# A change to a kernel

A Trainium2 kernel in raw Bass. Each change is traced through the code before it is run; then its result is given, and at the end why.

## The inputs

From the reference program:

~~~python
D_MODEL = 1024
BATCH = 1
SEQ = 1024
DEPTH = 2
DEC_BATCH = 8
DEC_SEQ = 1
PAST_LEN = 1024
PAGE_SIZE = 128
N_A = DEPTH // 2
N_B = DEPTH - N_A
M_HEADS = 4
M_DK = 128
M_DV = 256
M_CHUNK = 64
M_IN = 2 * M_HEADS * M_DK + 2 * M_HEADS * M_DV + 2 * M_HEADS
D_FF = 2816
CONV_W = 3
MLA_HEADS = 16
Q_LORA = 384
KV_LORA = 256
QK_NOPE = 64
QK_ROPE = 32
V_HEAD = 64
ROPE_THETA = 10000.0
Q_BLOCK = 128
ATT_SCALE = (QK_NOPE + QK_ROPE) ** -0.5
EPS = 1e-6
kernel_name = 'yoco_mlstm_mla_convffn_adaln_step'
~~~

The reference program's inputs, by name, type and shape:

~~~text
x_prompt: float32 [1, 1024, 1024]
x_sample: float32 [8, 1, 1024]
state_mlstm_C: float32 [1, 8, 4, 128, 256]
state_mlstm_n: float32 [1, 8, 4, 128]
state_mlstm_m: float32 [1, 8, 4]
state_conv: float32 [2, 8, 2, 2816]
cache_ckv: float32 [80, 128, 256]
cache_kpe: float32 [80, 128, 32]
page_table: int32 [8, 8]
c_prompt: float32 [1, 1024]
c_sample: float32 [8, 1024]
g_norm1: float32 [2, 1024]
g_norm2: float32 [2, 1024]
w_ada: float32 [2, 1024, 6144]
b_ada: float32 [2, 6144]
w_up: float32 [2, 1024, 5632]
w_conv: float32 [2, 3, 2816]
b_conv: float32 [2, 2816]
w_down: float32 [2, 2816, 1024]
w_m_in: float32 [1, 1024, 3080]
b_m_gates: float32 [1, 8]
g_m_head: float32 [1, 4, 256]
w_m_out: float32 [1, 1024, 1024]
g_kv_in: float32 [1024]
w_ada_kv: float32 [1024, 2048]
b_ada_kv: float32 [2048]
w_dkv: float32 [1024, 288]
g_kv: float32 [256]
w_uk: float32 [256, 16, 64]
w_uv: float32 [256, 16, 64]
w_dq: float32 [1, 1024, 384]
g_q: float32 [1, 384]
w_uq: float32 [1, 384, 1536]
w_o: float32 [1, 1024, 1024]
g_final: float32 [1024]
~~~

## The kernel

This version passes the check below. Parts that the changes do not touch are left out, as marked.

~~~python
from contextlib import ExitStack, contextmanager
import concourse.bass as bass
from concourse import mybir
F32 = mybir.dt.float32
F32R = mybir.dt.float32r
I32 = mybir.dt.int32
ALU = mybir.AluOpType
ACT = mybir.ActivationFunctionType
AX = mybir.AxisListType
P = 128
D = 1024
KT = D // P
SEQ = 1024
NS = 8
NT = SEQ + NS
# ... lines 16 to 18 left out
DV = 256
NCK = SEQ // P
NF = 2816 // P
EPS = 1e-6
MH = 16
KVL = 256
ATT_SCALE = float(64 + 32) ** -0.5
SH1, SC1, GT1, SH2, SC2, GT2 = 0, 8, 16, 24, 32, 40
MODL = 48
SHKV, SCKV = 96, 104
NMOD = 112
# ... lines 30 to 36 left out
U_DQ = U_DKV + 3
U_PAIR = U_DQ + 3
UPP = 6
U_FF1 = U_PAIR + 4 * UPP
# ... lines 41 to 43 left out
T_HEAD, TPH = 3, 22
# ... lines 45 to 47 left out
FF_FILLS = 4 + 10 * TPF + 8
T_N2 = T_FF0 + FF_FILLS
T_DKV = T_N2 + 1
# ... lines 51 to 64 stand in the diff
    def done(self, ins):
        ins.then_inc(self.sem, 1)
        self.k += 1
    def sync(self):
        at = self.base + self.k
        self.eng.wait_ge(self.sem, at if self.i is None else self.i * self.per + at)
    def link(self, ins):
        self.done(ins)
        self.sync()
    @contextmanager
    def loop(self, start, end, per):
        self.base += self.k - start * per
        self.k, self.per = 0, per
        with self.eng.Fori(start, end) as i:
            self.i = i
            yield i
            assert self.k == per, (self.k, per)
        self.base += end * per
        self.k, self.i = 0, None
# ... lines 84 to 86 left out
def program(nc, t, ctx):
    def sem(name):
        return ctx.enter_context(nc.semaphore(name))
    ps = ctx.enter_context(nc.psum_tensor("ps", [P, 8, 512], F32))
# ... lines 91 to 94 left out
    def flat(T, n, off=0):
        o = 1536 * (T % 2) + off
        return psf[:, o:o + n]
    START, LIMIT = 16512, 229344
    class Region:
        def __init__(self, at):
            self.at = at
        def __call__(self, name, shape, dt=F32):
            n = 4
            for d in shape[1:]:
                n *= d
            n = (n + 31) // 32 * 32
            out = nc.alloc_sbuf_tensor_at(name, shape, dt, offset=self.at)
            self.at += n
            assert self.at <= LIMIT, (name, self.at, LIMIT)
            return out
    R = Region(START)
    x = R("x", [P, KT, NT])
    raw = [R(f"w_raw{j}", [P, KT, P]) for j in range(2)]
    hi = [R(f"w_hi{j}", [P, KT, P], F32R) for j in range(2)]
    lo = [R(f"w_lo{j}", [P, KT, P], F32R) for j in range(2)]
    araw = [R(f"ada_raw{j}", [P, KT, P]) for j in range(2)]
    mod = R("mod", [P, NMOD, NC9])
# ... lines 118 to 122 left out
    ident = R("ident", [P, P])
# ... lines 124 to 128 left out
    R = Region(BASE)
# ... lines 130 to 133 left out
    dm, p_ = R("decay", [P, NCK, P]), R("p_m", [P, SEQ])
    wk, qw = R("wk", [P, NCK, P]), R("qw", [P, SEQ])
    R.at = o_pair
# ... lines 137 to 159 left out
    Q = Region(o_pair)
    g_, li, lf, m_ = (Q(n, [HEADS, NT]) for n in ("gate_g", "gate_li", "gate_lf", "gate_m"))
    Q = Region(o_hs)
    t3 = Q("gate_cols", [96, SEQ])
    rows = Q("gate_rows", [HEADS, 3, NT])
    Q = Region(o_bc + 4128)
    b_ = Q("gate_b", [HEADS, NT])
    Q = Region(o_bc + 8256)
    reset = Q("gate_reset", [HEADS, SEQ])
    nb = lambda t_, k, n=SEQ: t_[:, k * n:(k + 1) * n]
    M = dict(hnh=hnh_m, hnl=hnl_m, qT=nbuf_m[:, 0:NT], kT=nbuf_m[:, NT:2 * NT],
# ... lines 171 to 177 left out
             act_per=22, dve_per=PER["dve_m"])
# ... lines 179 to 182 left out
    R = Region(LIMIT - 2 * 4 * KT * P)
    hi.append(R("w_hi2", [P, KT, P], F32R))
    lo.append(R("w_lo2", [P, KT, P], F32R))
    R = Region(o_va)
# ... lines 187 to 189 left out
    TOP = LIMIT - 2 * 4 * KT * P
    ada_rows.append(Region(TOP - 4096)("ada_rows_f", [NC9, 2, 512]))
    def ffn_buffers(n):
        R = Region(BASE)
# ... lines 194 to 211 left out
    R = Region(BASE)
    B1 = dict(F0, sq=R("norm_squares_f0", [P, 2, SEQ]), acc=R("norm_sum_f0", [P, NT]))
    R = Region(BASE)
    L = {}
    L["ckh"], L["ckl"] = R("ck_head", [P, 2, NT], F32R), R("ck_rest", [P, 2, NT], F32R)
    L["cos"], L["sin"] = R("cos", [P, NT]), R("sin", [P, NT])
    o_kpr = R.at
    L["kpr"] = R("k_rot", [P, NT])
    L["cks"], L["kps"] = R("ck_samples", [P, 2, NS]), R("k_rot_samples", [32, NS])
    qsn, qsp = R("q_samples", [64, MH, NS]), R("q_rot_samples", [32, MH, NS])
# ... lines 222 to 229 left out
    assert R.at <= TOP, (R.at, TOP)
# ... lines 231 to 233 left out
    BL = dict(hnh=hn_L[0], hnl=hn_L[1], acc=acc_l, rstd=rstd_l,
              sq=nbuf_l[:, 0:2048].rearrange("p (j n) -> p j n", j=2),
              xr=nbuf_l[:, 0:2048].rearrange("p (j n) -> p j n", j=2),
              hf=nbuf_l[:, 2048:4096].rearrange("p (j n) -> p j n", j=2))
    R = Region(o_L)
    sq_l = R("norm_squares_l", [P, 2, SEQ])
# ... lines 240 to 257 stand in the diff
    E = Region(BASE)
    sum_f1 = E("norm_sum_f1", [P, NT])
    early = [(E(f"pages_ckv{j}", [P, NCK, KVL]), E(f"pages_kpe{j}", [P, NCK, 32])) for j in range(2)]
    Z["pt"] = E("pages", [1, NS * NCK], I32)
    assert E.at <= o_kpr
# ... lines 263 to 265 left out
    Q = Region(o_L)
    Z["cT"] = [R("keys_c0", [P, 2, SEQ + 1]), Q("keys_c1", [P, 2, SEQ + 1])]
    Z["kT"] = [R("keys_rot0", [32, SEQ + 1]), Q("keys_rot1", [32, SEQ + 1])]
    Z["pr"] = [R("probs0", [MH, SEQ + 1]), Q("probs1", [MH, SEQ + 1])]
# ... lines 270 to 276 left out
    B3 = dict(F1, sq=Q("norm_squares_f1", [P, 2, SEQ]), acc=sum_f1)
# ... lines 278 to 291 left out
    w_split = sem("w_split")
# ... lines 293 to 299 left out
    full = sem("full")
# ... lines 301 to 307 left out
    x_done = sem("x_done")
# ... lines 309 to 339 left out
    latent_out = sem("latent_out")
    q_ready = sem("q_ready")
    nm_ready = sem("nm_ready")
# ... lines 343 to 348 stand in the diff
    z_pe = sem("z_pe")
    z_dve = sem("z_dve")
    z_qb = sem("z_qb")
# ... lines 352 to 360 left out
    free = [sem("free0"), sem("free1")]
    pt_full = [sem("pt_full0"), sem("pt_full1")]
    pt_copied = [sem("pt_copied0"), sem("pt_copied1")]
    kv_loaded = [sem(f"kv_loaded{j}") for j in range(4)]
    A = Steps(nc.scalar, act_step)
    def fl(eng, T, i=0, tper=0):
        eng.wait_ge(full, T + 1 + i * tper)
    def ev(eng, T, i=0, tper=0):
        eng.wait_ge(free[T % 2], T // 2 + 1 + i * (tper // 2))
# ... lines 370 to 379 stand in the diff
        pool, s = nc.gpsimd, ring(u + per)
        pool.wait_ge(w_loaded[u % 2], (u // 2 + 1) * 16 + i * (per // 2 * 16))
        if free_fill is not None:
            fl(pool, free_fill, i, tper)
        pool.tensor_tensor(hi[s][:, 0:n, :], raw[u % 2][:, 0:n, :],
                           ones[:, :].unsqueeze(1).to_broadcast([P, n, P]), ALU.mult).then_inc(w_head, 1)
        pool.wait_ge(w_head, u + 1 + i * per)
        pool.tensor_tensor(lo[s][:, 0:n, :], raw[u % 2][:, 0:n, :], hi[s][:, 0:n, :].bitcast(F32),
                           ALU.subtract).then_inc(w_split, 1)
    def ring(u):
        if u < U_FF0:
            return [0, 1, 0, 1, 0, 0, 1, 0, 3][0 if u == U_GATES else 1 + (u - U_HEAD) % UPH]
        return (u - U_FF0) % 3
    def load_ada(u, i=0, per=0):
        if not (isinstance(i, int) and u + i * per < 2):
            nc.sync.wait_ge(a_used, u - 1 + i * per)
        at = u + i * per
        nc.sync.dma_start(araw[u % 2][:, :, :], t["ada_units"][bass.ds(at, 1)]
                          .rearrange("a p k c -> p (a k) c")).then_inc(a_loaded[u % 2], 16)
    def pe_ada_units(g, parts, bank, i=0, per=0, before=None):
        pe = nc.tensor
        if 0 in parts and before is not None:
            pe.wait_ge(a_free, before + i * per)
        for a in parts:
            pe.wait_ge(a_loaded[a % 2], (2 * g + a // 2 + 1) * 16 + i * (per * 32))
# ... lines 405 to 419 left out
    def dve_ada(g, bank, i=0, per=0):
        dve = nc.vector
        dve.wait_ge(a_turned, g + 1 + i * per)
        at = 4 * g + i * (4 * per)
# ... lines 424 to 427 left out
    def products(out, wh, wl, xh, xl, cols, first, last):
        for p_, (w, v) in enumerate(((wh, xh), (wh, xl), (wl, xh))):
            for c, (a, b) in enumerate(cols):
                mm = nc.tensor.matmul(out(c), w, v[:, a:b], start=(first and p_ == 0),
                                      stop=(last and p_ == 2))
        return mm
    THIRDS = [(c * CH, (c + 1) * CH) for c in range(3)]
    def pe_up(u, i, per, T, tper, xh, xl, wait_k=None):
# ... lines 436 to 438 left out
        for kt in range(KT):
# ... lines 440 to 444 left out
    def pe_down(us, i, per, T, tper, tiles, tile_ready=None):
# ... lines 446 to 471 left out
    def act_squares(n, x_final, B):
        act = nc.scalar
        for k in range(KT):
            x_final(k)
            used = 6 * n + (0 if k < 2 else max(1, k - 2))
            if used:
                act.wait_ge(sq_used, used)
            act.activation(B["sq"][:, k % 2, :], x[:, k, 0:SEQ], ACT.Square).then_inc(sq_ready, 1)
        x_final(KT)
        act.activation(nsm[:, :, :], x[:, :, SEQ:NT], ACT.Square).then_inc(sq_ready, 1)
# ... lines 482 to 513 left out
        A.link(act.activation(dst, flat(T, NT), ACT.Ln, scale=1.0 / width, bias=eps[:, 0:1]))
        act.activation(dst, dst, ACT.Exp, scale=-0.5).then_inc(free[T % 2], 1)
    def dve_norm_out(n, T, gain, scale_tile, shift_tile, B, S, used=None, keep=False):
# ... lines 517 to 545 left out
    def act_norm_out(n, shift_tile, B, used=None):
# ... lines 547 to 582 left out
    def pool_ffn(U, T, last):
        fills = ff_units()
        for k in range(4):
            split_unit(U + k, 0, 0, last if k < 3 else T, 0)
        with nc.gpsimd.Fori(1, 11) as i:
            for k in range(6):
                split_unit(U + 4 + k - 6, i, 6, T + fills[4 + k - 3] - 12, 12)
        for k in range(2):
            split_unit(U + 64 + k, 0, 0, T + 9 * 12 + fills[4 + k + 3], 0)
# ... lines 592 to 673 left out
        per = 2 + 14 + 1
# ... lines 675 to 704 left out
        sp = nc.sync
# ... lines 706 to 757 left out
        used = [T_HEAD + f for f in (12 - TPH, -1, 0, 1, 3, 2, 10, 9)]
# ... lines 759 to 830 left out
        qT, kT, vT, va, p_, wk, qw, ca, hs = (M[n] for n in ("qT", "kT", "vT", "va", "p", "wk", "qw", "caug", "hs"))
# ... lines 832 to 905 left out
    def act_mlstm(M):
        act = nc.scalar
        act_rows(M)
        with A.loop(0, HEADS, M["act_per"]) as h:
# ... lines 910 to 921 left out
            for c in range(NCK):
                ins = act.activation(M["wk"][:, c, :], flat(T(4), P, c * P), ACT.Copy,
                                     scale=M["colh"][:, 1, c:c + 1])
# ... lines 925 to 929 left out
            for b in range(NS):
                ins = act.activation(M["cs"][:, b, :], M["cs"][:, b, :], ACT.Copy,
                                     scale=M["bc"][:, 1, SEQ + b:SEQ + b + 1])
# ... lines 933 to 938 left out
            for c in range(NCK):
# ... lines 940 to 943 left out
                A.link(act.activation(M["hs"][:, c, 0:DV], flat(T(9), DV, 512 * (c % 2)), ACT.Square,
                                      accum_out=M["hv"][:, 0, c:c + 1]))
# ... lines 946 to 956 left out
    def dve_mlstm(S, M):
# ... lines 958 to 960 left out
        with S.loop(0, HEADS, M["dve_per"]) as h:
# ... lines 962 to 967 left out
            for c in range(NCK):
                ins = dve.scalar_tensor_tensor(M["dm"][:, c, :], bc[:, 0, c * P:(c + 1) * P],
# ... lines 970 to 996 left out
            for g in range(2):
                dve.wait_ge(samp_pe, 2 + g + 4 * h)
                for b in range(4):
                    bb = 4 * g + b
                    ins = dve.scalar_tensor_tensor(cs[:, bb, :], flat(T(8), DV, b * DV),
# ... lines 1002 to 1056 left out
            for j in range(2):
# ... lines 1058 to 1062 left out
                dve.scalar_tensor_tensor(of[:, j, 0:SEQ], flat(T2, SEQ), M["ghl"][:, j:j + 1],
                                         M["so"][:, j, 0:SEQ], ALU.mult, ALU.mult)\
                   .then_inc(free[T2 % 2], 1)
                ev(dve, T2, h, TPH)
                S.sync()
                dve.sem_inc(of_ready, 1)
                dve.wait_ge(oh_ready, j + 1 + 2 * h)
                dve.tensor_tensor(M["ol"][:, j, :], M["of"][:, j, :], M["oh"][:, j, :].bitcast(F32),
                                  ALU.subtract).then_inc(hho_ready, 1)
                if j == 0:
                    dve_ada(G_HEAD + 2, 6, h, GPH)
            dve.sem_inc(head_free, 1)
# ... lines 1075 to 1101 stand in the diff
                pe_up(u + k, 0, 0, T + k, 0, B["hnh"], B["hnl"], 9 * n + 2 if k == 0 else None)
        pe = nc.tensor
        for r, T, sums in ((3, T_CKN, L["ck_sum"]), (4, T_QN, L["cq_sum"])):
            pe.wait_ge(ss_ready, r + 1)
            take(T)
            for a, b in SUMS:
                mm = pe.matmul(flat(T, b - a, a), ones[:, :], sums[:, a:b], start=True, stop=True)
            mm.then_inc(full, 1)
    def latent_squares(S, T, raw_, tiles, sums, two):
# ... lines 1111 to 1119 left out
        dve.sem_inc(ss_ready, 1)
    def latent_split(S, T, raw_, tiles, gcol, rstd, xh, xl, first):
# ... lines 1122 to 1130 left out
        dve.sem_inc(lat_split, 1)
    def act_latent_raw(T, raw_, tiles):
        act = nc.scalar
        for k in range(tiles):
            fl(act, T + k)
            act.activation(raw_[:, k, :].rearrange("p (c n) -> p c n", n=CH), slot(T + k), ACT.Copy)\
               .then_inc(free[(T + k) % 2], 1)
    def act_latent_head(T, raw_, tiles, rstd, xh, first):
        act = nc.scalar
        act_rstd(T, tiles * P, rstd)
        for k in range(tiles):
            act.wait_ge(lat_ready, first + k + 1)
            act.activation(xh[:, k, :], raw_[:, k, :], ACT.Copy).then_inc(lat_head, 1)
    def dve_latent(S, B, L):
        dve = nc.vector
        T = T_DKV + 2
        cos, sin, ta, tb = L["cos"], L["sin"], L["ta0"], L["tb0"]
# ... lines 1148 to 1150 left out
        dve.tensor_tensor(c3(tb[64:96, :]), slot(T)[96:128], c3(sin[96:128, :]), ALU.mult)\
           .then_inc(free[T % 2], 1)
# ... lines 1153 to 1156 left out
        dve_norm_out(3, T_N2, 2, MODL + SC1, MODL + SH1, B, S, T_DKV + 2, keep=True)
        dve.wait_ge(hn_ready, 9 * 4)
        latent_squares(S, T_DKV, L["ckr"], 2, L["ck_sum"], L["sqt"])
        latent_squares(S, T_DQ, L["cqr"], 3, L["cq_sum"], L["sqt"])
        latent_split(S, T_CKN, L["ckr"], 2, lambda k: gn[:, 5, k:k + 1], L["ck_sum"],
                     L["ckh"], L["ckl"], 0)
        S.link(dve.tensor_copy(L["cks"][:, :, :], L["ckr"][:, :, SEQ:NT]))
        dve.sem_inc(latent_out, 1)
        latent_split(S, T_QN, L["cqr"], 3, lambda k: gn[:, 5, 2 + k:3 + k], L["cq_sum"],
                     L["cqh"], L["cql"], 2)
    def pe_attention(L, N):
# ... lines 1168 to 1369 stand in the diff
            for g in range(NCK):
                page = sp.value_load(Z["pt"][0:1, bass.ds(b * NCK + g, 1)], min_val=0, max_val=t["n_phys"] - 1)
                sp.dma_start(Z["kc"][j][:, g, :], t["cache_ckv"][bass.ds(page, 1)]
# ... lines 1373 to 1386 stand in the diff
            load(j, j)
        with sp.Fori(1, NS // 4) as i:
            for j in range(4):
# ... lines 1390 to 1395 left out
    def pe_two_sequences(hp, i, Z):
        pe = nc.tensor
        for j in range(2):
# ... lines 1399 to 1401 left out
            for a in range(2):
# ... lines 1403 to 1407 left out
                mm.then_inc(full, 1)
            for g in range(NCK):
                mm = pe.transpose(flat(T(2), P, g * P)[0:32], kp[:, g, :], ident[:, :])
            mm.then_inc(full, 1)
# ... lines 1412 to 1464 left out
        for p_ in range(8):
# ... lines 1466 to 1478 left out
    def act_samples(Z):
# ... lines 1480 to 1482 left out
        with act.Fori(0, NS // 4) as i:
            for hp in range(2):
# ... lines 1485 to 1489 left out
                for j in range(2):
                    T = T_SAMP + 8 * hp + 6 + j
                    act.wait_ge(z_nm, 1 + j + 2 * hp + 4 * i)
                    act.activation(Z["pr"][j][:, :], flat(T, SEQ + 1)[0:MH], ACT.Exp, bias=Z["nm"][:, j:j + 1],
                                   accum_out=Z["rs"][:, j:j + 1]).then_inc(free[T % 2], 1)
# ... lines 1495 to 1514 left out
                    dve.tensor_reduce(Z["nm"][:, j:j + 1], flat(T, SEQ + 1)[0:MH], AX.X, ALU.max, negate=True)\
# ... lines 1516 to 1538 left out
            S.done(dve.tensor_copy(Z["at"][r, :, :], v[r, :, e, :]))
# ... lines 1540 to 1547 left out
    def _(sp):
        for dst, name in ((sc, "c"), (b_ada, "b_ada"), (gn, "gains"), (ident, "ident"), (cmask, "cmask"),
                          (reset, "reset"), (gf, "g_final"), (gh, "g_head"), (bg, "b_gates"), (m0, "state_m")):
# ... lines 1551 to 1557 left out
        for l, (n, F, U) in enumerate(((1, F0, U_FF0), (4, F1, U_FF1))):
# ... lines 1559 to 1567 left out
            if l == 0:
                sp.wait_ge(out_done, 64)
                sp.dma_start(L["cos"][:, :], t["cos"]).then_inc(tables_in, 16)
                sp.dma_start(L["sin"][:, :], t["sin"]).then_inc(tables_in, 16)
# ... lines 1572 to 1578 left out
    def _(pool):
        pool.wait_ge(ones_ready, 2)
        pool_sum_squares(0, B0)
        pool_mlstm()
        pool_sum_squares(1, B1)
        pool_ffn(U_FF0, T_FF0, T_N1 - 1)
# ... lines 1585 to 1591 stand in the diff
        act.wait_ge(s_const, 10 * 16)
        act.wait_ge(ones_ready, 2)
        act.activation(sc[:, :, :], sc[:, :, :], ACT.Silu).then_inc(silu_ready, 1)
        act_squares(0, x_in, B0)
# ... lines 1596 to 1598 left out
        act_squares(1, x_added(27), B1)
# ... lines 1600 to 1607 left out
        act_norm_out(3, MODL + SH1, BL, T_DKV + 2)
        act_latent_raw(T_DQ, L["cqr"], 3)
        act_latent_head(T_CKN, L["ckr"], 2, L["ck_sum"], L["ckh"], 0)
        act_latent_head(T_QN, L["cqr"], 3, L["cq_sum"], L["cqh"], 2)
        act.wait_ge(latent_out, 1)
        act.dma_start(t["ckv_out"], L["ckr"][:, :, :]).then_inc(out_done, 16)
        act.dma_start(t["kpe_out"], L["kpr"][64:96, :]).then_inc(out_done, 16)
        act.dma_start(N["amask"][:, :], t["amask"]).then_inc(tables_in, 16)
# ... lines 1616 to 1622 stand in the diff
        act_squares(4, x_added(226), F1)
        act_rstd(T_N4, D, F1["rstd"][:, :])
    @block.tensor
    def _(pe):
# ... lines 1627 to 1629 left out
        for g in range(G_HEAD):
            pe_ada_units(g, range(4), 6 + g % 2, before=g - 1 if g > 1 else None)
# ... lines 1632 to 1646 left out
    def _(dve):
        S = Steps(dve, dve_step)
# ... lines 1649 to 1683 left out
def kernel(**a):
# ... lines 1685 to 1723 left out
        for pp in range(2):
# ... lines 1725 to 1780 left out
    t["row_scratch"] = nc.dram_tensor("row_scratch", (4, 3, 1032), _mybir.dt.float32, kind="Internal").ap()
# ... lines 1782 to 1795 left out
~~~

## The check

Each version is built for the chip and then run in the instruction-level simulator with its race detector on. The run must end, and the outputs must be finite and agree with the reference within bounds. A version can fail by a data race, a semaphore race, a deadlock, NaN or inf, wrong values, a read of memory that it has not written, or a refusal by the build. The simulator fills memory that was never written with NaN and refuses most reads of bytes that still belong to an earlier tile.

## Change 1, to the kernel above

~~~diff
--- before.py
+++ after.py
@@ -51,14 +51,31 @@
 T_DQ = T_DKV + 3
 T_CKN = T_DQ + 3
 T_QN = T_CKN + 1
-T_PAIR, TPP, TP1 = T_QN + 1, 50, 21
-TQ, TR, TK, TV = range(4)
-T_SAMP = T_PAIR + 4 * TPP
+T_PAIR, PAIRS = T_QN + 1, 2 * 4
+TQ, TR, TK = range(3)
+T_SAMP = T_PAIR + PAIRS * 20 + 4 * KT
+def pair_fill(p, k):
+    return T_PAIR + 20 * p + KT * max(0, (p - 1) // 2) + k
+def wo_fill(i, m):
+    return T_PAIR + 20 * (2 * i + 2) + KT * i + (3 if i < 3 else 0) + m
+def v_fill(p):
+    return pair_fill(p, 3) + (KT if p % 2 == 0 and p else 0)
+def score_fill(p, n):
+    return v_fill(p) + 1 + n
+PAIR_UNITS = []
+for _p in range(PAIRS):
+    PAIR_UNITS.append((_p, "main"))
+    if _p % 2 == 0 and _p:
+        PAIR_UNITS += [(_p // 2 - 1, "out0"), (_p // 2 - 1, "out1")]
+    PAIR_UNITS.append((_p, "values"))
+PAIR_UNITS += [(3, "out0"), (3, "out1")]
+def pair_unit(p, kind):
+    return U_PAIR + PAIR_UNITS.index((p, kind))
 TPS = 4
 T_N3 = T_SAMP + NS * TPS
 T_FF1 = T_N3 + 1
 T_N4 = T_FF1 + FF_FILLS
-PER = {"dve_m": 34, "act_n": 8, "dve_n": 74, "dve_z": 28}
+PER = {"dve_m": 34, "dve_z": 28}
 class Steps:
     def __init__(self, eng, sem):
         self.eng, self.sem, self.base, self.k, self.i, self.per = eng, sem, 0, 0, None, 0
@@ -240,18 +257,23 @@
     B2 = dict(BL, sq=sq_l, acc=R("norm_sum_l", [P, NT]))
     R = Region(o_L)
     L["cqh"], L["cql"] = R("cq_head", [P, 3, NT], F32R), R("cq_rest", [P, 3, NT], F32R)
-    N = dict(qsn=qsn, qsp=qsp, act_per=PER["act_n"], dve_per=PER["dve_n"])
+    N = dict(qsn=qsn, qsp=qsp)
     o_mask = R.at
     N["amask"] = R("causal_mask", [P, P])
-    N["nm"], N["rs"], N["ri"] = R("neg_max", [P, 2]), R("row_sum", [P, 4]), R("row_inv", [P, 2])
+    N["nm"], N["rs"] = R("neg_max", [P, 4]), R("row_sum", [P, 8])
+    Q = Region(o_kpr)
+    N["ri"], N["att"] = Q("row_inv", [P, 2, 2, P]), Q("att_turned", [P, 2, 256])
+    assert Q.at <= o_kpr + 4 * NT
     o_att = R.at
     N["q"], N["k"] = R("q_heads", [P, 2, SEQ]), R("k_heads", [P, 2, SEQ])
     N["v"] = R("v_tokens", [P, NCK, P])
-    N["pex"] = R("p_exp", [P, 2, SEQ])
-    N["pt"] = R("p_turned", [P, 4, 512])
-    N["att"] = R("att_tokens", [P, NCK, P])
+    N["pex"] = R("p_exp", [P, 4, SEQ])
+    pt_ = R("p_turned", [P, 6, 512])
+    N["pt"] = [pt_[:, j, :] for j in range(6)] + [araw[j // 2][:, 4 * (j % 2):4 * (j % 2) + 4, :]
+                                                  .rearrange("p k c -> p (k c)") for j in range(4)]
     N["ath"], N["atl"] = R("att_head", [P, 2, SEQ], F32R), R("att_rest", [P, 2, SEQ], F32R)
     N["ta"], N["tb"] = R("rot_a", [64, NT]), R("rot_b", [64, NT])
+    assert R.at <= TOP, (R.at, TOP)
     R = Region(o_att)
     Z = {}
     Z["wuk"], Z["wuv"] = R("w_uk_turned", [64, MH, KVL]), R("w_uv_plain", [P, 2, SEQ])
@@ -343,6 +365,8 @@
     o_full = sem("o_full")
     o_free = sem("o_free")
     at_head = sem("at_head")
+    at_ready = sem("at_ready")
+    ri_ready = sem("ri_ready")
     samp_w = sem("samp_w")
     pages_in = sem("pages_in")
     kv_used = sem("kv_used")
@@ -370,10 +394,10 @@
     def take(T, i=0, tper=0):
         if not (isinstance(i, int) and T // 2 + i * (tper // 2) == 0):
             nc.tensor.wait_ge(free[T % 2], T // 2 + i * (tper // 2))
-    def load_unit(u, i=0, per=0, n=KT):
+    def load_unit(u, i=0, per=0, n=KT, place=None):
         if not (isinstance(i, int) and u + i * per < 2):
             nc.sync.wait_ge(w_split, u - 1 + i * per)
-        at = u + i * per
+        at = u + i * per if place is None else place
         nc.sync.dma_start(raw[u % 2][:, 0:n, :], t["w_units"][bass.ds(at, 1), :, 0:n, :]
                           .rearrange("a p k c -> p (a k) c")).then_inc(w_loaded[u % 2], 16)
     def split_unit(u, i, per, free_fill, tper, n=KT):
@@ -1075,27 +1099,61 @@
             dve.wait_ge(a_free, G_HEAD + GPH + h * GPH)
             dve_add_down(T(14), h, TPH, GT1, M["tmp"])
     HALVES = [(0, 512), (512, 1024)]
-    GROUPS = [(n, k0, min(4, n % 8 + 1 - k0)) for n in range(16) for k0 in range(0, n % 8 + 1, 4)]
-    NG = len(GROUPS)
+    def key_blocks(m):
+        return 2 * m + 2
+    CHUNKS = []
+    for u_ in range(9):
+        if u_ >= 3 and u_ % 2 == 0:
+            CHUNKS.append(("inv", u_ // 2 - 2, 0))
+        if u_ < 8:
+            CHUNKS += [("p", u_, j) for j in range(u_ // 2 + 1)]
+    CHUNKS.append(("inv", 3, 0))
+    NCH = len(CHUNKS)
+    P_CHUNKS = [c for c in CHUNKS if c[0] == "p"]
+    def chunk(c):
+        at = CHUNKS.index(c)
+        return at % 2, at // 2
+    def chunk_full(eng, p, c):
+        side, at = chunk(c)
+        eng.wait_ge(pt_full[side], at + 1 + p * (NCH // 2))
+    def copies_before(p, c):
+        at = CHUNKS.index(c)
+        return p * COPIES[at % 2] + sum(1 for k in range(at % 2, at, 2) if CHUNKS[k][0] == "p")
+    COPIES = [sum(1 for k in range(s, NCH, 2) if CHUNKS[k][0] == "p") for s in range(2)]
+    def chunk_take(pe, p, c):
+        at = CHUNKS.index(c)
+        if at >= 2:
+            q, before = p, CHUNKS[at - 2]
+        elif p:
+            q, before = p - 1, CHUNKS[at - 2 + NCH]
+        else:
+            return
+        if before[0] == "p":
+            pe.wait_ge(pt_copied[at % 2], copies_before(q, before) + 1)
+        else:
+            pe.wait_ge(o_free, 4 * q + before[1] + 1)
+    def ring_at(c):
+        return P_CHUNKS.index(c) % 10
     def pool_mla():
         for k in range(3):
             split_unit(U_DKV + k, 0, 0, T_FF0 + FF_FILLS - 1 if k < 2 else T_FF0 + FF_FILLS - 1, 0)
         for k in range(3):
             split_unit(U_DQ + k, 0, 0, T_DKV + k, 0)
-        fl(nc.gpsimd, T_DQ + 2)
-        used = [TK, TV, TP1 + TK, TP1 + TV, 49, 49]
-        with nc.gpsimd.Fori(0, 4) as i:
-            for k in range(UPP):
-                f = used[k - 3] if k >= 3 else used[k + 3] - TPP
-                split_unit(U_PAIR + k, i, UPP, T_PAIR + f, TPP, 2 if k in (1, 3) else KT)
+        used = [T_DQ, T_DQ + 1, T_DQ + 2]
+        for p, kind in PAIR_UNITS:
+            u = pair_unit(p, kind)
+            split_unit(u, 0, 0, used[u - U_PAIR], 0, 2 if kind == "values" else KT)
+            used.append(pair_fill(p, TK) if kind == "main" else v_fill(p) if kind == "values"
+                        else wo_fill(p, KT - 1))
     def sp_mla():
         for k in range(3):
             load_unit(U_DKV + k)
         for k in range(3):
             load_unit(U_DQ + k)
-        with nc.sync.Fori(0, 4) as i:
-            for k in range(UPP):
-                load_unit(U_PAIR + k, i, UPP, 2 if k in (1, 3) else KT)
+        for p, kind in PAIR_UNITS:
+            at = U_PAIR + (6 * (p // 2) + 2 * (p % 2) + (kind == "values") if kind in ("main", "values")
+                           else 6 * p + 4 + (kind == "out1"))
+            load_unit(pair_unit(p, kind), 0, 0, 2 if kind == "values" else KT, at)
     def pe_latent(B, L):
         for n, u, T in ((2, U_DKV, T_DKV), (3, U_DQ, T_DQ)):
             for k in range(3):
@@ -1168,202 +1226,267 @@
         pe = nc.tensor
         ckh, ckl, cqh, cql = L["ckh"], L["ckl"], L["cqh"], L["cql"]
         pe.wait_ge(lat_split, 2)
-        with pe.Fori(0, 4) as i:
-            for pp in range(2):
-                T = lambda k: T_PAIR + 21 * pp + k
-                u = U_PAIR + 2 * pp
-                pe.wait_ge(w_split, u + 1 + i * UPP)
-                s = ring(u)
-                for part in range(2):
-                    take(T(TQ + part), i, TPP)
-                    for kt in range(3):
-                        mm = products(lambda c: flat(T(TQ + part), 512 if c < 2 else NS, 512 * c),
-                                      hi[s][:, 3 * part + kt, :], lo[s][:, 3 * part + kt, :],
-                                      cqh[:, kt, :], cql[:, kt, :], HALVES + [(SEQ, NT)],
-                                      kt == 0, kt == 2)
-                    mm.then_inc(full, 1)
-                take(T(TK), i, TPP)
+        def queries_keys(p):
+            u = pair_unit(p, "main")
+            s = ring(u)
+            pe.wait_ge(w_split, u + 1)
+            if p:
+                pe.wait_ge(o_free, 4 * p - 1)
+            for part, T in ((0, pair_fill(p, TQ)), (1, pair_fill(p, TR))):
+                take(T)
+                for kt in range(3):
+                    mm = products(lambda c: flat(T, 512 if c < 2 else NS, 512 * c),
+                                  hi[s][:, 3 * part + kt, :], lo[s][:, 3 * part + kt, :],
+                                  cqh[:, kt, :], cql[:, kt, :], HALVES + [(SEQ, NT)],
+                                  kt == 0, kt == 2)
+                mm.then_inc(full, 1)
+            T = pair_fill(p, TK)
+            take(T)
+            for kt in range(2):
+                mm = products(lambda c: flat(T, 512, 512 * c), hi[s][:, 6 + kt, :],
+                              lo[s][:, 6 + kt, :], ckh[:, kt, :], ckl[:, kt, :], HALVES,
+                              kt == 0, kt == 1)
+            mm.then_inc(full, 1)
+        def values_of_tokens(p):
+            u, T = pair_unit(p, "values"), v_fill(p)
+            s = ring(u)
+            pe.wait_ge(w_split, u + 1)
+            take(T)
+            for j in range(NCK):
+                tk = slice(j * P, (j + 1) * P)
                 for kt in range(2):
-                    mm = products(lambda c: flat(T(TK), 512, 512 * c), hi[s][:, 6 + kt, :],
-                                  lo[s][:, 6 + kt, :], ckh[:, kt, :], ckl[:, kt, :], HALVES,
-                                  kt == 0, kt == 1)
-                mm.then_inc(full, 1)
-                s = ring(u + 1)
-                pe.wait_ge(w_split, u + 2 + i * UPP)
-                take(T(TV), i, TPP)
-                for j in range(NCK):
-                    tk = slice(j * P, (j + 1) * P)
-                    for kt in range(2):
-                        for p_, (a, b) in enumerate(((ckh, hi), (ckh, lo), (ckl, hi))):
-                            mm = pe.matmul(flat(T(TV), P, j * P), a[:, kt, tk], b[s][:, kt, :],
-                                           start=(kt + p_ == 0), stop=(kt == 1 and p_ == 2))
-                mm.then_inc(full, 1)
-                ev(pe, T(TK), i, TPP)
-                pe.wait_ge(q_ready, 1 + pp + 2 * i)
-                pair = lambda n: n + pp * 16
-                def scores(n):
-                    e, qt = n // 8, n % 8
-                    take(T(4 + n), i, TPP)
-                    w = (qt + 1) * P
-                    for c in range(0, w, 512):
-                        mm = pe.matmul(flat(T(4 + n), min(512, w - c), c),
-                                       N["q"][0:96, e, qt * P:(qt + 1) * P],
-                                       N["k"][0:96, e, c:min(w, c + 512)], start=True, stop=True)
-                    mm.then_inc(full, 1)
-                def turn(n):
-                    ev(pe, T(4 + n), i, TPP)
-                    for g, (gn_, k0, m) in enumerate(GROUPS):
-                        if gn_ == n:
-                            if g >= 2:
-                                pe.wait_ge(pt_copied[g % 2], g // 2 + pp * NG // 2 + i * NG)
-                            for k in range(m):
-                                mm = pe.transpose(ps[:, 6 + g % 2, k * P:(k + 1) * P],
-                                                  N["pex"][:, n % 2, (k0 + k) * P:(k0 + k + 1) * P],
-                                                  ident[:, :])
-                            mm.then_inc(pt_full[g % 2], 1)
-                def values(n):
-                    e, qt = n // 8, n % 8
-                    if n >= 2:
-                        pe.wait_ge(o_free, pair(n - 1) + 32 * i)
-                    if n == 0:
-                        ev(pe, T(TV), i, TPP)
-                    o = ps[:, 2 + 3 * (n % 2), 0:64]
-                    for g, (gn_, k0, m) in enumerate(GROUPS):
-                        if gn_ == n:
-                            pe.wait_ge(pt_copied[g % 2], g // 2 + 1 + pp * NG // 2 + i * NG)
-                            for k in range(m):
-                                mm = pe.matmul(o, N["pt"][:, g % 4, k * P:(k + 1) * P],
-                                               N["v"][:, k0 + k, e * 64:(e + 1) * 64],
-                                               start=(k0 + k == 0), stop=(k0 + k == qt))
-                    mm.then_inc(o_full, 1)
-                scores(0)
-                for n in range(17):
-                    if n < 15:
-                        scores(n + 1)
-                    if n < 16:
-                        turn(n)
-                    if n:
-                        values(n - 1)
-                pe.wait_ge(o_free, pair(16) + 32 * i)
-                take(T(20), i, TPP)
-                for qt in range(NCK):
-                    mm = pe.transpose(flat(T(20), P, qt * P), N["att"][:, qt, :], ident[:, :])
-                mm.then_inc(full, 1)
-            T = lambda k: T_PAIR + k
-            pe.wait_ge(w_split, U_PAIR + 6 + i * UPP)
-            ev(pe, T(41), i, TPP)
+                    for p_, (a, b) in enumerate(((ckh, hi), (ckh, lo), (ckl, hi))):
+                        mm = pe.matmul(flat(T, P, j * P), a[:, kt, tk], b[s][:, kt, :],
+                                       start=(kt + p_ == 0), stop=(kt == 1 and p_ == 2))
+            mm.then_inc(full, 1)
+        def scores(p, n):
+            e, qt, T = n % 4 // 2, n // 4 * 2 + n % 2, score_fill(p, n)
+            take(T)
+            w = (qt + 1) * P
+            for c in range(0, w, 512):
+                mm = pe.matmul(flat(T, min(512, w - c), c),
+                               N["q"][0:96, e, qt * P:(qt + 1) * P],
+                               N["k"][0:96, e, c:min(w, c + 512)], start=True, stop=True)
+            mm.then_inc(full, 1)
+        def turn(p, u):
+            m = u // 2
+            ev(pe, score_fill(p, 2 * u + 1))
+            for j in range(m + 1):
+                chunk_take(pe, p, ("p", u, j))
+                side, _ = chunk(("p", u, j))
+                at = 0
+                for kb in (2 * j, 2 * j + 1):
+                    for t_ in range(2):
+                        if kb <= 2 * m + t_:
+                            mm = pe.transpose(ps[:, 6 + side, at:at + P],
+                                              N["pex"][:, (2 * u + t_) % 4, kb * P:(kb + 1) * P],
+                                              ident[:, :])
+                            at += P
+                mm.then_inc(pt_full[side], 1)
+        def values(p, m, kbs):
+            o = ps[:, 2 + 3 * (m % 2), 16:16 + 256]
+            if kbs[0] == 0:
+                if 4 * p + m >= 2:
+                    pe.wait_ge(o_free, 4 * p + m - 1)
+                if m == 0:
+                    ev(pe, v_fill(p))
+            for kb in kbs:
+                for e in range(2):
+                    c = ("p", 2 * m + e, kb // 2)
+                    if kb % 2 == 0 or kb == kbs[0]:
+                        pe.wait_ge(pt_copied[chunk(c)[0]], copies_before(p, c) + 1)
+                    a = P if kb == 2 * m + 1 else 0
+                    mm = pe.matmul(o[64 * e:64 * e + 64, a:256],
+                                   N["v"][:, kb, e * 64:(e + 1) * 64],
+                                   N["pt"][ring_at(c)][:, 256 * (kb % 2):256 * (kb % 2) + 256 - a],
+                                   start=(kb == 0), stop=(kb == 2 * m + 1))
+            if kbs[-1] == 2 * m + 1:
+                mm.then_inc(o_full, 1)
+                c = ("inv", m, 0)
+                chunk_take(pe, p, c)
+                side, _ = chunk(c)
+                pe.wait_ge(ri_ready, 4 * p + m + 1)
+                for t_ in range(2):
+                    mm = pe.transpose(ps[:, 6 + side, t_ * P:(t_ + 1) * P], N["ri"][:, m % 2, t_, :], ident[:, :])
+                mm.then_inc(pt_full[side], 1)
+        def out(i):
+            us = [pair_unit(i, "out0"), pair_unit(i, "out1")]
+            pe.wait_ge(w_split, us[1] + 1)
+            pe.wait_ge(at_ready, 8 * (i + 1))
             for m in range(KT):
-                take(T(42 + m), i, TPP)
+                T = wo_fill(i, m)
+                take(T)
                 for pp in range(2):
-                    s = ring(U_PAIR + 4 + pp)
-                    mm = products(lambda c: flat(T(42 + m), 512, 512 * c), hi[s][:, m, :], lo[s][:, m, :],
+                    s = ring(us[pp])
+                    mm = products(lambda c: flat(T, 512, 512 * c), hi[s][:, m, :], lo[s][:, m, :],
                                   N["ath"][:, pp, :], N["atl"][:, pp, :], HALVES, pp == 0, pp == 1)
                 mm.then_inc(full, 1)
+        for p in range(PAIRS):
+            queries_keys(p)
+            if p:
+                values(p - 1, 3, range(8))
+            if p and p % 2 == 0:
+                out(p // 2 - 1)
+            values_of_tokens(p)
+            ev(pe, pair_fill(p, TK))
+            pe.wait_ge(q_ready, 1 + p)
+            for n in range(2):
+                scores(p, n)
+            for u in range(1, 9):
+                if u < 8:
+                    scores(p, 2 * u)
+                if u >= 3:
+                    m = (u - 3) // 2
+                    values(p, m, range(m + 1) if u % 2 else range(m + 1, 2 * m + 2))
+                if u < 8:
+                    scores(p, 2 * u + 1)
+                turn(p, u - 1)
+        values(PAIRS - 1, 3, range(8))
+        out(3)
+    def copy_chunks(eng, p, u, side, N):
+        for j in range(u // 2 + 1):
+            c = ("p", u, j)
+            if chunk(c)[0] == side:
+                chunk_full(eng, p, c)
+                k = 20 * p + P_CHUNKS.index(c) - 10
+                if k >= 0:
+                    eng.wait_ge(o_full, 4 * (k // 20) + P_CHUNKS[k % 20][1] // 2 + 1)
+                w = 384 if j == u // 2 else 512
+                dst, src = N["pt"][ring_at(c)][:, 0:w], ps[:, 6 + side, 0:w]
+                ins = eng.tensor_copy(dst, src) if side else eng.activation(dst, src, ACT.Copy)
+                ins.then_inc(pt_copied[side], 1)
     def act_attention(N):
         act = nc.scalar
         q, k_ = N["q"], N["k"]
-        with A.loop(0, 4, N["act_per"]) as i:
-            for pp in range(2):
-                T = lambda k: T_PAIR + 21 * pp + k
-                fl(act, T(TQ), i, TPP)
-                for e in range(2):
-                    A.done(act.activation(q[0:64, e, :], flat(T(TQ), SEQ)[64 * e:64 * e + 64], ACT.Copy,
-                                          scale=ATT_SCALE))
-                    ins = act.activation(N["qsn"][:, bass.ds(4 * i + 2 * pp + e, 1), :],
-                                         flat(T(TQ), NS, SEQ)[64 * e:64 * e + 64].unsqueeze(1),
-                                         ACT.Copy, scale=ATT_SCALE)
-                    if e:
-                        ins.then_inc(free[T(TQ) % 2], 1)
-                    else:
-                        A.done(ins)
-                fl(act, T(TK), i, TPP)
-                A.done(act.activation(k_[0:64, 0, :], flat(T(TK), SEQ)[0:64], ACT.Copy))
-                act.activation(k_[0:64, 1, :], flat(T(TK), SEQ)[64:128], ACT.Copy)\
-                   .then_inc(free[T(TK) % 2], 1)
-                pair = lambda n: n + pp * 16
-                def exps(n):
-                    w = (n % 8 + 1) * P
-                    act.wait_ge(nm_ready, pair(n + 1) + 32 * i)
-                    if n >= 2:
-                        g = [j for j, gr in enumerate(GROUPS) if gr[0] == n - 2][-1]
-                        act.wait_ge(pt_full[g % 2], g // 2 + 1 + pp * NG // 2 + i * NG)
-                    act.activation(N["pex"][:, n % 2, 0:w], flat(T(4 + n), w), ACT.Exp,
-                                   bias=N["nm"][:, n % 2:n % 2 + 1], accum_out=N["rs"][:, n % 4:n % 4 + 1])\
-                       .then_inc(free[T(4 + n) % 2], 1)
-                exps(0)
-                for n in range(16):
-                    if n < 15:
-                        exps(n + 1)
-                    copy_group(act, n, 0, i, pp, N)
-                fl(act, T(20), i, TPP)
-                act.activation(N["ath"][:, pp, :], flat(T(20), SEQ), ACT.Copy).then_inc(at_head, 1)
-    def copy_group(eng, n, side, i, pp, N):
-        for g, (gn_, k0, m) in enumerate(GROUPS):
-            if gn_ == n and g % 2 == side:
-                eng.wait_ge(pt_full[side], g // 2 + 1 + pp * NG // 2 + i * NG)
-                if g >= 4:
-                    eng.wait_ge(o_full, GROUPS[g - 4][0] + 1 + pp * 16 + 32 * i)
-                dst, src = N["pt"][:, g % 4, 0:m * P], ps[:, 6 + side, 0:m * P]
-                ins = eng.tensor_copy(dst, src) if side else eng.activation(dst, src, ACT.Copy)
-                ins.then_inc(pt_copied[side], 1)
+        def head_of_out(p, m):
+            act.wait_ge(o_free, 4 * p + m + 1)
+            act.activation(N["ath"][:, p % 2, 256 * m:256 * m + 256], N["att"][:, m % 2, :], ACT.Copy)\
+               .then_inc(at_head, 1)
+        def exps(p, n):
+            qt, T = n // 4 * 2 + n % 2, score_fill(p, n)
+            w = (qt + 1) * P
+            act.wait_ge(nm_ready, 16 * p + n + 1)
+            if 16 * p + n >= 4:
+                pq, u = divmod((16 * p + n - 4) // 2, 8)
+                chunk_full(act, pq, ("p", u, u // 2))
+            act.activation(N["pex"][:, n % 4, 0:w], flat(T, w), ACT.Exp,
+                           bias=N["nm"][:, n % 4:n % 4 + 1], accum_out=N["rs"][:, n % 8:n % 8 + 1])\
+               .then_inc(free[T % 2], 1)
+        for p in range(PAIRS):
+            T = pair_fill(p, TQ)
+            fl(act, T)
+            for e in range(2):
+                A.done(act.activation(q[0:64, e, :], flat(T, SEQ)[64 * e:64 * e + 64], ACT.Copy,
+                                      scale=ATT_SCALE))
+                ins = act.activation(N["qsn"][:, 2 * p + e:2 * p + e + 1, :],
+                                     flat(T, NS, SEQ)[64 * e:64 * e + 64].unsqueeze(1),
+                                     ACT.Copy, scale=ATT_SCALE)
+                if e:
+                    ins.then_inc(free[T % 2], 1)
+                else:
+                    A.done(ins)
+            T = pair_fill(p, TK)
+            fl(act, T)
+            A.done(act.activation(k_[0:64, 0, :], flat(T, SEQ)[0:64], ACT.Copy))
+            act.activation(k_[0:64, 1, :], flat(T, SEQ)[64:128], ACT.Copy).then_inc(free[T % 2], 1)
+            if p:
+                head_of_out(p - 1, 3)
+            exps(p, 0)
+            exps(p, 1)
+            for u in range(1, 9):
+                for n in (2 * u, 2 * u + 1):
+                    if n < 16:
+                        exps(p, n)
+                if u >= 3 and u % 2 == 0:
+                    head_of_out(p, u // 2 - 2)
+                copy_chunks(act, p, u - 1, 0, N)
+        head_of_out(PAIRS - 1, 3)
     def dve_attention(S, L, N):
         dve = nc.vector
         q, k_, ta, tb = N["q"], N["k"], N["ta"], N["tb"]
         for e in range(2):
             S.done(dve.tensor_copy(k_[64:96, e, :], L["kpr"][64:96, 0:SEQ]))
-        with S.loop(0, 4, N["dve_per"]) as i:
-            for pp in range(2):
-                T = lambda k: T_PAIR + 21 * pp + k
-                fl(dve, T(TR), i, TPP)
-                S.done(dve.scalar_tensor_tensor(ta[:, :], flat(T(TR), NT)[0:64], ATT_SCALE,
-                                                L["cos"][0:64, :], ALU.mult, ALU.mult))
-                dve.scalar_tensor_tensor(tb[:, :], flat(T(TR), NT)[64:128], ATT_SCALE,
-                                         L["sin"][64:128, :], ALU.mult, ALU.mult)\
-                   .then_inc(free[T(TR) % 2], 1)
-                ev(dve, T(TR), i, TPP)
-                S.sync()
-                for e in range(2):
-                    r = slice(32 * e, 32 * e + 32)
-                    S.done(dve.tensor_tensor(q[64:96, e, :], ta[r, 0:SEQ], tb[r, 0:SEQ], ALU.add))
-                    S.done(dve.tensor_tensor(N["qsp"][:, bass.ds(4 * i + 2 * pp + e, 1), :],
-                                             ta[r, SEQ:NT].unsqueeze(1), tb[r, SEQ:NT].unsqueeze(1),
-                                             ALU.add))
-                S.sync()
-                dve.sem_inc(q_ready, 1)
-                fl(dve, T(TV), i, TPP)
-                dve.tensor_copy(N["v"][:, :, :].rearrange("p j c -> p (j c)"), flat(T(TV), SEQ))\
-                   .then_inc(free[T(TV) % 2], 1)
-                pair = lambda n: n + pp * 16
-                def row_max(n):
-                    qt = n % 8
-                    fl(dve, T(4 + n), i, TPP)
-                    d = flat(T(4 + n), P, qt * P)
-                    S.link(dve.tensor_tensor(d, d, N["amask"][:, :], ALU.add))
-                    dve.tensor_reduce(N["nm"][:, n % 2:n % 2 + 1], flat(T(4 + n), (qt + 1) * P), AX.X,
-                                      ALU.max, negate=True).then_inc(nm_ready, 1)
-                def out(n):
-                    e, qt = n // 8, n % 8
-                    ev(dve, T(4 + n), i, TPP)
-                    S.link(dve.reciprocal(N["ri"][:, n % 2:n % 2 + 1], N["rs"][:, n % 4:n % 4 + 1]))
-                    dve.wait_ge(o_full, pair(n + 1) + 32 * i)
-                    dve.tensor_scalar(N["att"][:, qt, e * 64:(e + 1) * 64], ps[:, 2 + 3 * (n % 2), 0:64],
-                                      N["ri"][:, n % 2:n % 2 + 1], None, ALU.mult).then_inc(o_free, 1)
-                row_max(0)
-                for n in range(17):
-                    if n < 15:
-                        row_max(n + 1)
+        S.sync()
+        def rotate(p):
+            T = pair_fill(p, TR)
+            fl(dve, T)
+            S.done(dve.scalar_tensor_tensor(ta[:, :], flat(T, NT)[0:64], ATT_SCALE,
+                                            L["cos"][0:64, :], ALU.mult, ALU.mult))
+            dve.scalar_tensor_tensor(tb[:, :], flat(T, NT)[64:128], ATT_SCALE,
+                                     L["sin"][64:128, :], ALU.mult, ALU.mult)\
+               .then_inc(free[T % 2], 1)
+            ev(dve, T)
+            S.sync()
+            for e in range(2):
+                r = slice(32 * e, 32 * e + 32)
+                S.done(dve.tensor_tensor(q[64:96, e, :], ta[r, 0:SEQ], tb[r, 0:SEQ], ALU.add))
+                S.done(dve.tensor_tensor(N["qsp"][:, 2 * p + e:2 * p + e + 1, :],
+                                         ta[r, SEQ:NT].unsqueeze(1), tb[r, SEQ:NT].unsqueeze(1),
+                                         ALU.add))
+            S.sync()
+            dve.sem_inc(q_ready, 1)
+        def row_max(p, n):
+            qt, T = n // 4 * 2 + n % 2, score_fill(p, n)
+            fl(dve, T)
+            d = flat(T, P, qt * P)
+            S.link(dve.tensor_tensor(d, d, N["amask"][:, :], ALU.add))
+            dve.tensor_reduce(N["nm"][:, n % 4:n % 4 + 1], flat(T, (qt + 1) * P), AX.X,
+                              ALU.max, negate=True).then_inc(nm_ready, 1)
+        def inverses(p, m):
+            for n in range(4 * m, 4 * m + 4):
+                e = n % 4 // 2
+                ev(dve, score_fill(p, n))
+                ins = dve.reciprocal(N["ri"][:, m % 2, n % 2, 64 * e:64 * e + 64],
+                                     N["rs"][:, n % 8:n % 8 + 1].to_broadcast([P, 64]))
+                if n % 4 == 3:
+                    ins.then_inc(ri_ready, 1)
+                else:
+                    S.done(ins)
+        def out_scaled(p, m):
+            c = ("inv", m, 0)
+            side, _ = chunk(c)
+            chunk_full(dve, p, c)
+            dve.wait_ge(o_full, 4 * p + m + 1)
+            dve.tensor_tensor(N["att"][:, m % 2, :], ps[:, 2 + 3 * (m % 2), 16:16 + 256],
+                              ps[:, 6 + side, 0:256], ALU.mult).then_inc(o_free, 1)
+        def out_rest(p, m):
+            dve.wait_ge(at_head, 4 * p + m + 1)
+            dve.tensor_tensor(N["atl"][:, p % 2, 256 * m:256 * m + 256], N["att"][:, m % 2, :],
+                              N["ath"][:, p % 2, 256 * m:256 * m + 256].bitcast(F32),
+                              ALU.subtract).then_inc(at_ready, 1)
+        def add_out(i):
+            for m in range(KT):
+                T = wo_fill(i, m)
+                fl(dve, T)
+                dve.scalar_tensor_tensor(x[:, m, 0:SEQ], flat(T, SEQ), mod[:, MODL + GT1 + m, 0:1],
+                                         x[:, m, 0:SEQ], ALU.mult, ALU.add).then_inc(free[T % 2], 1)
+        for p in range(PAIRS):
+            rotate(p)
+            if p:
+                out_scaled(p - 1, 3)
+                out_rest(p - 1, 3)
+            if p and p % 2 == 0:
+                add_out(p // 2 - 1)
+            T = v_fill(p)
+            fl(dve, T)
+            dve.tensor_copy(N["v"][:, :, :].rearrange("p j c -> p (j c)"), flat(T, SEQ))\
+               .then_inc(free[T % 2], 1)
+            row_max(p, 0)
+            row_max(p, 1)
+            for u in range(1, 9):
+                for n in (2 * u, 2 * u + 1):
                     if n < 16:
-                        copy_group(dve, n, 1, i, pp, N)
-                    if n:
-                        out(n - 1)
-                dve.wait_ge(at_head, 1 + pp + 2 * i)
-                dve.tensor_tensor(N["atl"][:, pp, :], flat(T(20), SEQ), N["ath"][:, pp, :].bitcast(F32),
-                                  ALU.subtract).then_inc(free[T(20) % 2], 1)
-            for m in range(KT):
-                T42 = T_PAIR + 42 + m
-                fl(dve, T42, i, TPP)
-                dve.scalar_tensor_tensor(x[:, m, 0:SEQ], flat(T42, SEQ), mod[:, MODL + GT1 + m, 0:1],
-                                         x[:, m, 0:SEQ], ALU.mult, ALU.add).then_inc(free[T42 % 2], 1)
+                        row_max(p, n)
+                if u % 2 == 0:
+                    inverses(p, u // 2 - 1)
+                    if u >= 3:
+                        out_scaled(p, u // 2 - 2)
+                copy_chunks(dve, p, u - 1, 1, N)
+                if u >= 3 and u % 2 == 0:
+                    out_rest(p, u // 2 - 2)
+        out_scaled(PAIRS - 1, 3)
+        out_rest(PAIRS - 1, 3)
+        add_out(3)
     def sp_samples(Z):
         sp = nc.sync
         def load(b, j):
@@ -1373,14 +1496,13 @@
                              .rearrange("a p c -> p (a c)")).then_inc(kv_loaded[j], 16)
                 sp.dma_start(Z["kp"][j][:, g, :], t["cache_kpe"][bass.ds(page, 1)]
                              .rearrange("a p c -> p (a c)")).then_inc(kv_loaded[j], 16)
-        last = T_PAIR + 3 * TPP + TP1
-        ev(sp, last + TR)
-        fl(sp, last + TV)
+        ev(sp, pair_fill(PAIRS - 1, TR))
+        fl(sp, v_fill(PAIRS - 1))
         sp.dma_start(Z["pt"][:, :], t["page_table"]).then_inc(pages_in, 16)
         sp.wait_ge(pages_in, 16)
         for j in range(2):
             load(j, j)
-        fl(sp, T_PAIR + 4 * TPP - 1)
+        fl(sp, wo_fill(3, KT - 1))
         sp.dma_start(Z["wuk"][:, :, :], t["w_ukT"]).then_inc(samp_w, 16)
         sp.dma_start(Z["wuv"][:, :, :], t["w_uv"]).then_inc(samp_w, 16)
         for j in range(2, 4):
@@ -1585,7 +1707,7 @@
         pool_sum_squares(2, B2)
         pool_mla()
         pool_sum_squares(3, B3)
-        pool_ffn(U_FF1, T_FF1, T_PAIR + 4 * TPP - 1)
+        pool_ffn(U_FF1, T_FF1, wo_fill(3, KT - 1))
         pool_sum_squares(4, F1)
     @block.scalar
     def _(act):
@@ -1616,7 +1738,7 @@
         act.wait_ge(out_done, 16 * 6)
         act_attention(N)
         act_samples(Z)
-        act_squares(3, lambda k: ev(act, T_PAIR + 42 + k + 3 * TPP) if k < KT else act.wait_ge(x_done, 136), B3)
+        act_squares(3, lambda k: ev(act, wo_fill(3, k)) if k < KT else act.wait_ge(x_done, 136), B3)
         act_rstd(T_N3, D, F1["rstd"][:, :])
         act_norm_out(4, MODL + SH2, F1)
         act_ffn(4, 1, T_FF1, F1)
~~~

### Trace

1. Hunks in the diff's order.
 - Constants: fill numbers become `pair_fill`, `wo_fill`, `v_fill`, `score_fill`; weight units are listed in `PAIR_UNITS`.
 - SBUF: `ri` and `att` move onto `o_kpr`; `pex` gets 4 slots, `rs` 8, `nm` 4; `pt` is a ring of 10, four of them inside `araw`.
 - Semaphores `at_ready` and `ri_ready` are new.
 - `load_unit` gains `place`.
 - `CHUNKS` numbers the users of PSUM banks 6 and 7, tracked by `pt_full` and `pt_copied`; `GROUPS` goes.
 - `pool_mla` and `sp_mla` are unrolled.
 - `pe_attention`, `act_attention` and `dve_attention` are rewritten, with transposed outputs in banks 2 and 5.
 - `sp_samples`, `pool_ffn` and `act_squares` get the new last fills.

2. Fill counts. `T_SAMP = T_PAIR + 8*20 + 4*8` adds 192; before it was 4*50 = 200. A pair uses Q, R, K, V and 16 scores, which is 20. `v_fill(2)` is `pair_fill(2, 3) + 8`. With `pair_fill(2, k) = T_PAIR + 40 + k`, V lands at 51 and `wo_fill(0, m) = T_PAIR + 40 + 3 + m` covers 43..50. Scores of pair 2 are 52..67, and `pair_fill(3, 0) = 60 + 8 = 68`. For i = 3, `wo_fill` starts at 160 + 24 = 184 and ends at 191. The fills are contiguous, and PE takes them in that order.

3. Weight units. 8 main + 8 values + 8 out = 24, equal to `4 * UPP`, so `U_FF1` stays right. `place` for p = 3 values is 18 + 2 + 1 = 21, and out1 of i = 3 is 18 + 4 + 1 = 23. The split of unit u waits for the reader of unit u-3 through `used`, three entries behind, matching `(u - U_FF0) % 3`. This closes.

4. Region on `o_kpr`. `ri` is 2*2*128*4 = 2048 bytes and `att` is 2*256*4 = 2048, together 4096, within 4*1032 = 4128. Could `ri` overwrite `kpr` while it is read? The DVE copies of `kpr` are followed by `S.sync()`. The output DMA of `kpr` finishes before `act.wait_ge(out_done, 16 * 6)`, and DVE writes `ri` only after `ev(dve, score_fill(p, n))`, an ACT increment that comes later. Closed.

5. Bank layout. `flat` uses banks 0 to 2 or 3 to 5; scores of at most 1024 columns leave banks 2 and 5 for the outputs, and banks 6 and 7 carry the transposes. `o[64*e:64*e+64]` has each head in its own pair of quadrants, so the two start flags do not clear one another. The pages agree: the Trainium skill's PSUM page states that a first matmul clears its bank only over the quadrants it writes.

6. The chunk order is built by hand. Going through `for u_ in range(9)`: index 0 is (p,0,0); 1 is (p,1,0); 2 and 3 are (p,2,0), (p,2,1); 4 and 5 are (p,3,0), (p,3,1). At `u_ = 4` the inverse is appended first, so 6 is (inv,0). Then 7..9 are p4, 10..12 p5, 13 inv1, 14..17 p6, 18..21 p7, 22 inv2, 23 inv3. `NCH` is 24. There are 20 p chunks, so the ring of 10 wraps evenly.

7. Question: does PE issue the transposes in that order? The loop for pair 0 runs `for u in range(1, 9)`, with `turn(p, u - 1)` last.
 - u = 1: turn(0), index 0.
 - u = 2: turn(1), index 1.
 - u = 3: `values(0, 0, range(1))`, then turn(2), indices 2 and 3.
 - u = 4: `values(0, 0, range(1, 2))`, and only after it turn(3).
 In the u = 4 trip `kbs[-1]` is 1 = 2*0 + 1, so the block that transposes `ri` runs, before turn(3). The actual order is p0, p1, p2, inv0, p3, while the table says p0, p1, p2, p3, inv0.

8. Is the difference harmless? The block calls `chunk_take(pe, 0, ("inv", 0, 0))`. `at` is 6, so `before = CHUNKS[4] = ("p", 3, 0)`. Since it is a p chunk, PE executes `pe.wait_ge(pt_copied[0], copies_before(0, before) + 1)`. `copies_before` counts p chunks at indices 0 and 2, which is 2; the wait is for `pt_copied[0] >= 3`.

9. Who can give the third increment? Side 0 copies come from ACT through `copy_chunks(act, p, u - 1, 0, N)`. For units 0 to 2 they cover indices 0 and 2, so `pt_copied[0]` reaches 2. The third is (p,3,0), guarded by `chunk_full`: `side, at = 0, 2`, hence `pt_full[0] >= 3`. `pt_full[0]` is incremented only by PE's transposes; indices 0 and 2 have given 2. The third would come from turn(3), behind PE's blocked wait, or from the inverse transpose itself, also behind it.

10. Could anything else release it? DVE increments only `pt_copied[1]`. `out_scaled` increments `o_free`, which this wait does not watch, and it too waits on `pt_full[0] >= 4` (`at // 2 + 1` with at = 6). ACT in its u = 4 trip also calls `head_of_out(0, 0)`, which waits for `o_free >= 1` and so cannot even reach the copy of unit 3. PE, ACT and DVE therefore stand still. The wait on the PE queue is a sequencer wait with no later instruction able to pass it in a way that raises a semaphore.

11. Does the run reach this point? `scores(0, 8)` takes the side freed by earlier `exps`, and `values` of block 0 waits for copies of (p,0,0) and (p,1,0), indices 0 and 1, which are done. `exps` for n = 4 waits on the full mark of unit 0, which exists. The first ring wrap, `k >= 0`, starts only at the eleventh p chunk. Nothing stops earlier in pair 0.

12. Remaining places. `araw` as `pt` slots relies on the modulation loads being finished; `SCKV` is used by the preceding norms, and the exact load schedule is in left-out lines. In pair 1 PE runs `values(0, 3, ...)` into bank 5, where the rotation may still read its sample columns if `T_PAIR` is even, which rests on left-out lines; that lies beyond the point reached. The new last fills in `sp_samples` and `pool_ffn` agree with step 2.

13. Weighing: the circular wait in pair 0 at u = 4 depends on no timing. PE needs the copy of (p,3,0), which needs a transpose that PE issues later. The possible bank overlap in pair 1 comes after it. The forecast is a hang, found when the simulator can make no more progress.

Verdict before the run: it deadlocks (chance of passing: 3 in 100).

### Result

The version was refused by the build.

~~~text
AssertionError: tensor_tensor: in0 and in1 cannot both be in PSUM; an instruction reads at most one non-scalar input from PSUM (copy one to SBUF first)
  line 1768, in program: @block.vector
  line 1793, in _: dve_attention(S, L, N)
  line 1483, in dve_attention: out_scaled(p, u // 2 - 2)
  line 1450, in out_scaled: dve.tensor_tensor(N["att"][:, m % 2, :], ps[:, 2 + 3 * (m % 2), 16:16 + 256],
~~~

## Trying a fix

The message points to the product in `out_scaled`: `in0` is `ps[:, 2 + 3 * (m % 2), 16:16 + 256]`, `in1` is `ps[:, 6 + side, 0:256]`. Both are PSUM; the change added this product of the output and the turned inverse sums. One must first reach SBUF. `att` slot `m % 2` is free then, so the inverses are copied there, linked, and multiplied in place, which costs no space. The refusal hid the circular wait of steps 6 to 10: PE issues `inv0` before `turn(3)`, but `CHUNKS` lists it after. ACT and DVE also serve `inv0` before unit 3, so the table is the place to mend: each inverse goes before odd unit 3, 5 or 7, as number `u_ // 2 - 1`.

~~~diff
--- before.py
+++ after.py
@@ -1104,6 +1104,6 @@
     CHUNKS = []
     for u_ in range(9):
-        if u_ >= 3 and u_ % 2 == 0:
-            CHUNKS.append(("inv", u_ // 2 - 2, 0))
+        if u_ >= 3 and u_ % 2 == 1:
+            CHUNKS.append(("inv", u_ // 2 - 1, 0))
         if u_ < 8:
             CHUNKS += [("p", u_, j) for j in range(u_ // 2 + 1)]
@@ -1448,6 +1448,7 @@
             chunk_full(dve, p, c)
             dve.wait_ge(o_full, 4 * p + m + 1)
+            S.link(dve.tensor_copy(N["att"][:, m % 2, :], ps[:, 6 + side, 0:256]))
             dve.tensor_tensor(N["att"][:, m % 2, :], ps[:, 2 + 3 * (m % 2), 16:16 + 256],
-                              ps[:, 6 + side, 0:256], ALU.mult).then_inc(o_free, 1)
+                              N["att"][:, m % 2, :], ALU.mult).then_inc(o_free, 1)
         def out_rest(p, m):
             dve.wait_ge(at_head, 4 * p + m + 1)
~~~

Each product now reads PSUM once, and `o_free` still follows both bank reads. The earlier `att` readers finish before its slot is rewritten. The inverses get indices 4, 10, 18 and 23, matching PE's order; `NCH` stays 24 and the 20 p chunks keep their ring order, so the counts close across pairs. `S` only gains unlooped steps. The remaining risks are the reuse of `araw`, and bank 5 under the rotation if `T_PAIR` is even, which rests on left-out lines. Chance of passing: 80 in 100.

The patched version passed the check.

The run confirms the two edits together; neither was tested alone, and the patched version was not run on a chip. The patch cures both faults and keeps the layout of the change. It gives up reading the inverses for the product straight from PSUM: DVE first copies them to SBUF and waits for that copy, while the outputs are still read from PSUM. "each inverse goes before odd unit 3, 5 or 7" holds for three of the four; `("inv", 3, 0)` stays last.

## Why change 1 failed

The rule that decides is a limit of one non-scalar PSUM input for a VectorE instruction, given by the message and by the Trainium skill's PSUM page. The inverses are a full tensor input, so the exception for pointer scalars does not apply. Before the change, the `tensor_scalar` in `out` took its factor from a column of `N["ri"]` in SBUF. Separately, a table that numbers the waits on shared banks has to follow the order in which PE issues.

On a chip. The build refuses this version, so no program exists and nothing reaches a chip.

The trace in hindsight. No step checked the operands of `out_scaled`. Step 5 placed outputs in banks 2 and 5 and transposes in banks 6 and 7, and step 10 discussed `out_scaled` only for its waits. That one VectorE instruction may read both was assumed.

The cycle in steps 7 to 9 recounts correctly. No run showed that hang, since the build refused first, and the patched version renumbers the table without it.

Step 10 names the wrong stopping places. `scores(0, 9)` comes after PE's blocked wait, so DVE would stop in `row_max(0, 9)` and ACT in `exps(0, 9)`. Step 3 gives 21 as the place of the p = 3 values unit; it is 6 + 2 + 1 = 9. The lines behind the possible overlap in step 12 are unchanged in the patched version, which passed the check.

To carry over. When a change gives a VectorE instruction two tensor inputs, or moves one of them to PSUM, check the memory of both before tracing semaphores: at most one may be in PSUM, and pointer scalars do not count. Refusals by the build come ahead of any hang.
